# A change to a kernel

A Trainium2 kernel in Tile. Each change is traced through the code before it is run; then its result is given, and at the end why.

## The inputs

From the reference program:

~~~python
D_MODEL = 2048
BATCH = 1
SEQ = 256
DEPTH = 1
ATT_HEAD_DIM = 64
ATT_Q_HEADS = 16
ATT_KV_HEADS = 4
ATT_GROUP = ATT_Q_HEADS // ATT_KV_HEADS
WINDOW = 128
ATT_BLOCK = WINDOW
ATT_WIDTH = ATT_Q_HEADS * ATT_HEAD_DIM
KV_WIDTH = ATT_KV_HEADS * ATT_HEAD_DIM
POOL_WINDOWS = (2, 4, 8, 16)
POOL_GROUPS = len(POOL_WINDOWS)
POOL_WIDTH = D_MODEL // 2
POOL_GROUP_DIM = POOL_WIDTH // POOL_GROUPS
D_INNER = D_MODEL
SSM_HEAD_DIM = 64
SSM_HEADS = D_INNER // SSM_HEAD_DIM
SSM_GROUPS = 4
HEADS_PER_GROUP = SSM_HEADS // SSM_GROUPS
D_STATE = 128
CONV_K = 4
CHUNK = 128
CONV_CH = D_INNER + 2 * SSM_GROUPS * D_STATE
N_BRANCH = 3
D_FF = -(-8 * D_MODEL // (3 * 256)) * 256
EPS = 1e-6
IN_WIDTHS = (ATT_WIDTH, KV_WIDTH, KV_WIDTH, POOL_WIDTH, D_INNER, CONV_CH, SSM_HEADS, N_BRANCH * D_MODEL)
IN_COLS = sum(IN_WIDTHS)
kernel_name = 'hybrid_gated_swa_pool_ssd_block'
_drawn_inputs = setup_inputs
def setup_inputs(seed: int = 0) -> dict:
    key = jax.random.key(seed)
    ks = jax.random.split(key, 24)
    f32 = jnp.float32
    def nrm(k, shape, scale):
        return jax.random.normal(k, shape, f32) * scale
    dt0 = jnp.exp(jax.random.uniform(ks[6], (DEPTH, SSM_HEADS), f32, np.log(1e-3), np.log(1e-1)))
    dt_bias = dt0 + jnp.log(-jnp.expm1(-dt0))
    a_log = jnp.log(jax.random.uniform(ks[7], (DEPTH, SSM_HEADS), f32, 1.0, 16.0))
    return {
        'x': nrm(ks[0], (BATCH, SEQ, D_MODEL), 1.0),
        'ln1_w': 1.0 + nrm(ks[1], (DEPTH, D_MODEL), 0.05),
        'w_in': nrm(ks[2], (DEPTH, D_MODEL, IN_COLS), D_MODEL ** -0.5),
        'attn_sink': nrm(ks[3], (DEPTH, ATT_Q_HEADS), 0.5),
        'conv_w': nrm(ks[4], (DEPTH, CONV_K, CONV_CH), CONV_K ** -0.5),
        'conv_b': nrm(ks[5], (DEPTH, CONV_CH), 0.02),
        'dt_bias': dt_bias,
        'a_log': a_log,
        'd_skip': 1.0 + nrm(ks[8], (DEPTH, SSM_HEADS), 0.1),
        'ssm_norm_w': 1.0 + nrm(ks[9], (DEPTH, D_INNER), 0.05),
        'pool_w': nrm(ks[10], (DEPTH, POOL_GROUPS, POOL_GROUP_DIM, POOL_GROUP_DIM), POOL_GROUP_DIM ** -0.5),
        'pool_scale': 1.0 + nrm(ks[11], (DEPTH, POOL_WIDTH), 0.1),
        'w_attn_br': nrm(ks[12], (DEPTH, ATT_WIDTH, D_MODEL), ATT_WIDTH ** -0.5),
        'w_pool_br': nrm(ks[13], (DEPTH, POOL_WIDTH, D_MODEL), POOL_WIDTH ** -0.5),
        'w_ssm_br': nrm(ks[14], (DEPTH, D_INNER, D_MODEL), D_INNER ** -0.5),
        'w_out': nrm(ks[15], (DEPTH, D_MODEL, D_MODEL), D_MODEL ** -0.5),
        'ln2_w': 1.0 + nrm(ks[16], (DEPTH, D_MODEL), 0.05),
        'w_gate_up': nrm(ks[17], (DEPTH, D_MODEL, 2 * D_FF), D_MODEL ** -0.5),
        'w_down': nrm(ks[18], (DEPTH, D_FF, D_MODEL), D_FF ** -0.5),
        'final_w': 1.0 + nrm(ks[19], (D_MODEL,), 0.05),
    }
def setup_inputs(seed=0):
    import zlib
    import numpy as np
    out = dict(_drawn_inputs(seed))
    spreads = {}
    factors = {'attn_sink': 8.0, 'conv_b': 4.188}
    for name, (base, spread) in spreads.items():
        noise = np.random.default_rng([zlib.crc32(name.encode()), seed]).standard_normal(out[name].shape)
        drawn = base * np.exp(spread * noise) if base else spread * noise
        out[name] = __import__('jax').numpy.asarray(drawn.astype(out[name].dtype))
    for name, factor in factors.items():
        out[name] = (out[name] * factor).astype(out[name].dtype)
    return out
~~~

## The kernel

This version passes the check below. Lines that stand in the diff are not repeated here, as marked.

~~~python
# ... lines 1 to 3 stand in the diff
import concourse.tile as tile
from concourse import mybir
from concourse._compat import with_exitstack
F32 = mybir.dt.float32
F32R = mybir.dt.float32r
AF = mybir.ActivationFunctionType
ALU = mybir.AluOpType
AX = mybir.AxisListType
P = 128
D = 2048
SEQ = 256
T = SEQ // P
EPS = 1e-6
KD = D // P
HD = 64
KVH = 4
QG = 4
C_Q = 0
C_K = 1024
C_V = 1280
C_U = 1536
C_Z = 2560
C_XBC = 4608
C_DT = 7680
C_G = 7712
NB = 512
POOL_WINDOWS = (2, 4, 8, 16)
PADW = 16
SSM_HEADS = 32
GROUPS = 4
HPG = 8
DFF = 5632
FB = DFF // NB
FF_HALVES = (range(0, 6), range(6, FB))
NEG = -1e30
K_ID = 0
K_LE = 128
K_GT = 256
K_MC = 384
K_MP = 512
K_IV = 640
K_N = K_IV + 4 * PADW
def constants():
    c = np.zeros((P, K_N), np.float32)
    r = np.arange(P)
    c[:, K_ID:K_ID + P] = np.eye(P)
    c[:, K_LE:K_LE + P] = r[:, None] <= r[None, :]
    c[:, K_GT:K_GT + P] = r[:, None] > r[None, :]
    c[:, K_MC:K_MC + P] = np.where(r[None, :] > r[:, None], 0.0, NEG)
    c[:, K_MP:K_MP + P] = np.where(r[None, :] <= r[:, None], 0.0, NEG)
    for g, w in enumerate(POOL_WINDOWS):
        n = np.minimum(np.arange(PADW) + 1, w).astype(np.float32)
        c[:, K_IV + g * PADW:K_IV + (g + 1) * PADW] = np.float32(1.0) / n
    return c
@with_exitstack
def hybrid_block(ctx: ExitStack, tc: tile.TileContext, ins, out):
    nc = tc.nc
    pe, dve, act, pool, sp = nc.tensor, nc.vector, nc.scalar, nc.gpsimd, nc.sync
    const = ctx.enter_context(tc.tile_pool(name="const", bufs=1))
    wpool = ctx.enter_context(tc.tile_pool(name="wpool", bufs=1))
    work = ctx.enter_context(tc.tile_pool(name="work", bufs=1))
    small = ctx.enter_context(tc.tile_pool(name="small", bufs=1))
    ps_acc = ctx.enter_context(tc.tile_pool(name="ps_acc", bufs=4, space=bass.MemoryType.PSUM))
# ... lines 67 to 75 stand in the diff
        return small.tile([P, *shape], F32, tag=name, name=name, bufs=bufs)
    def acc():
        return ps_acc.tile([P, NB], F32, tag="acc", name="acc")
    def tr():
        return ps_tr.tile([P, NB], F32, tag="tr", name="tr")
    def sm():
        return ps_sm.tile([P, NB], F32, tag="sm", name="sm")
    def bc(ap, shape):
# ... lines 84 to 89 stand in the diff
            dve.tensor_tensor(lo, src, hi.bitcast(F32), ALU.subtract)
        else:
            act.activation(hi, src, AF.Copy, scale=scale)
            dve.scalar_tensor_tensor(lo, src, scale, hi.bitcast(F32), ALU.mult, ALU.subtract)
    def weights(loads, shape):
        raw = wpool.tile([P, *shape], F32, tag="raw", name="raw", bufs=3)
        for to, src in loads:
            sp.dma_start(to(raw), src)
        n, cols = shape
        parts = []
        for h in range(2):
            a, b = h * (n // 2), (h + 1) * (n // 2)
            hi = wpool.tile([P, b - a, cols], F32R, tag="whi", name="whi", bufs=4)
            lo = wpool.tile([P, b - a, cols], F32R, tag="wlo", name="wlo", bufs=4)
            split(raw[:, a:b], hi, lo)
            parts.append((a, b, hi, lo))
        return parts
    def rows(w, k0, n, c0, cols):
        return w[k0 * P:(k0 + n) * P, c0:c0 + cols].rearrange("(k p) c -> p k c", p=P)
    class Parts:
        def __init__(self, n, name):
            self.t = [
                (k4([4, SEQ], F32R, f"{name}_hi"), k4([4, SEQ], F32R, f"{name}_lo")) for _ in range(n // 4)
            ]
        def hi(self, k):
            return self.t[k // 4][0][:, k % 4, :]
        def lo(self, k):
            return self.t[k // 4][1][:, k % 4, :]
# ... lines 118 to 138 stand in the diff
    def channels_block(a, loads_of):
        accs = [acc() for _ in range(2)]
        for i in range(0, KD, 8):
            for s, e, hi, lo in weights(loads_of(i), [8, 256]):
                for j in range(e - s):
# ... lines 144 to 191 stand in the diff
        dve.tensor_tensor(q, q, v, ALU.mult)
        dve.tensor_scalar(q, q, -0.5, 1.5, ALU.mult, ALU.add)
        dve.tensor_tensor(r, r, q, ALU.mult)
        return r
    def transposed(block, k0, dst, scale=None):
        for kk in range(0, 4, 2):
            p = tr().rearrange("p (k s) -> p k s", k=2)
            for k in range(2):
                for t in range(T):
                    pe.transpose(
                        p[:, k, t * P:(t + 1) * P], block[:, t, (kk + k) * P:(kk + k + 1) * P], ident
                    )
            if scale is None:
                hi, lo = dst.two(k0 + kk)
                split(p, hi, lo)
            else:
# ... lines 208 to 215 stand in the diff
                act.activation(junk, xs4[j][:, t, :], AF.Square, accum_out=ss1[:, t, j:j + 1])
            else:
# ... lines 218 to 271 stand in the diff
    s2 = tiny(hs, "sp_s2", 1)
    pl = tiny(hs, "sp_p", 1)
    dt = tiny(hs, "dt", 1)
    dve.scalar_tensor_tensor(e_, dt_in, -1.0, dt_in, ALU.mult, ALU.min)
    act.activation(e_, e_, AF.Exp)
    dve.tensor_scalar(s_, e_, 2.0, None, ALU.add)
    dve.reciprocal(s_, s_)
    dve.tensor_tensor(s_, s_, e_, ALU.mult)
    dve.tensor_tensor(s2, s_, s_, ALU.mult)
    top = 19
    dve.tensor_scalar(pl, s2, 2.0 / top, 2.0 / (top - 2), ALU.mult, ALU.add)
    for m in range(top - 4, 0, -2):
        dve.tensor_tensor(pl, pl, s2, ALU.mult)
        dve.tensor_scalar(pl, pl, 2.0 / m, None, ALU.add)
    dve.tensor_tensor(pl, pl, s_, ALU.mult)
    dve.scalar_tensor_tensor(dt, dt_in, 0.0, pl, ALU.max, ALU.add)
    ea = const.tile([P, SSM_HEADS], F32, name="ea")
    act.activation(ea, heads[:, 1, :], AF.Exp)
    dta = tiny(hs, "dta", 1)
    dve.scalar_tensor_tensor(dta, dt, -1.0, ea.unsqueeze(1).broadcast_to([P, *hs]), ALU.mult, ALU.mult)
    dta_hi = small.tile([P, *hs], F32R, tag="dta_hi", name="dta_hi", bufs=1)
    dta_lo = tiny(hs, "dta_lo", 1)
    dve.tensor_copy(dta_hi, dta)
    dve.tensor_tensor(dta_lo, dta, dta_hi.bitcast(F32), ALU.subtract)
    cs = sm()
    pe.matmul(cs[:, :SSM_HEADS], lhsT=le, rhs=dta[:, 1, :], start=True, stop=True)
    pe.matmul(
        cs[:, SSM_HEADS:2 * SSM_HEADS], lhsT=cst[:, K_GT:K_GT + P], rhs=dta[:, 0, :], start=True, stop=True
    )
# ... lines 301 to 326 stand in the diff
                dve.tensor_tensor(
                    S[:, h0:h0 + nh, :],
                    p[:, :nh * w].rearrange("p (h k) -> p h k", h=nh),
                    mask.unsqueeze(1).broadcast_to([P, nh, w]),
                    ALU.add,
                )
            nm = tiny([QG], "nm")
            den = tiny([QG], "den")
            es = tiny([QG], "es")
            dve.tensor_reduce(nm, S, AX.X, ALU.max, negate=True)
            dve.tensor_tensor(nm, nm, nsink[:, 4 * j:4 * j + 4], ALU.min)
            dve.tensor_tensor(es, sink[:, 4 * j:4 * j + 4], nm, ALU.add)
            for i in range(QG):
                act.activation(
                    S[:, i, :], S[:, i, :], AF.Exp, bias=nm[:, i:i + 1], accum_out=den[:, i:i + 1]
                )
            act.activation(es, es, AF.Exp)
# ... lines 344 to 389 stand in the diff
            dve.tensor_tensor(
                d,
                le.unsqueeze(1).broadcast_to([P, HPG, P]),
                bc((part.bitcast(F32) if part.dtype == F32R else part)[:, c, g * HPG:(g + 1) * HPG], [P, HPG, P]),
# ... lines 394 to 462 stand in the diff
                dve.tensor_tensor(sg[:, t, :], a, sg[:, t, :], ALU.mult)
                pool.tensor_tensor(m4[j][:, t, :], m4[j][:, t, :], sg[:, t, :], ALU.add)
# ... lines 465 to 479 stand in the diff
        mx = k2([2, SEQ], F32, "mx")
        sv = src[:, :, PADW:]
        dve.scalar_tensor_tensor(mx, sv, 1.0 / win, U[:, :, PADW:], ALU.mult, ALU.subtract)
        fx = tiny([2, PADW], "fx")
        iv = cst[:, K_IV + g * PADW:K_IV + (g + 1) * PADW].unsqueeze(1).broadcast_to([P, 2, PADW])
        dve.tensor_tensor(fx, sv[:, :, :PADW], iv, ALU.mult)
        dve.tensor_tensor(mx[:, :, :PADW], fx, U[:, :, PADW:2 * PADW], ALU.subtract)
        hi, lo = k2([2, SEQ], F32R, "mx_hi"), k2([2, SEQ], F32R, "mx_lo")
        split(mx, hi, lo)
        mixed.append((hi, lo))
    sg_pool = [gate(1, 0)]
    po = Parts(8, "po")
    pw = ins["pool_w"][0].rearrange("g (c p) d -> p (g c) d", p=P)
    for s, e, whi, wlo in weights([(lambda r: r[:, :, :], pw)], [8, 256]):
        for g in range(s // 2, e // 2):
            mhi, mlo = mixed[g]
            p = sm().rearrange("p (k s) -> p k s", k=2)
            for d in range(2):
# ... lines 498 to 506 stand in the diff
    for j in range(4):
        if j:
# ... lines 509 to 545 stand in the diff
        transposed(x2[j], 4 * j, x2p, lambda k: vcol("ln2_w", k))
    ssum2 = tiny([T], "ssum2", 1)
# ... lines 548 to 589 stand in the diff
    "final_w",
]
def kernel(**inputs):
    import concourse.bacc as bacc
    from concourse.bass_utils import run_bass_kernel_spmd
    nc = bacc.Bacc("TRN2", target_bir_lowering=False, num_devices=1)
    arrays, aps = {}, {}
    given = {name: np.ascontiguousarray(inputs[name]) for name in _INS}
    given["cst"] = constants()
    for name, a in given.items():
        arrays[f"in_{name}_dram"] = a
        aps[name] = nc.dram_tensor(f"in_{name}_dram", a.shape, mybir.dt.from_np(a.dtype), kind="ExternalInput").ap()
    out = nc.dram_tensor("out_0_dram", (1, SEQ, D), F32, kind="ExternalOutput").ap()
    with tile.TileContext(nc) as tc:
        hybrid_block(tc, aps, out)
    r = run_bass_kernel_spmd(nc, [arrays], core_ids=[0])
    return r.results[0]["out_0_dram"]
~~~

## The check

Each version is built for the chip and then run in the instruction-level simulator with its race detector on. The run must end, and the outputs must be finite and agree with the reference within bounds. A version can fail by a data race, a semaphore race, a deadlock, NaN or inf, wrong values, a read of memory that it has not written, or a refusal by the build. The simulator fills memory that was never written with NaN and refuses most reads of bytes that still belong to an earlier tile. Tile gives a tile its slot at its first write; tiles of one tag take their slots in the order in which the code first writes them, while other ready work may be reordered; a deadlock over slots is found when the kernel is built.

## Change 1, to the kernel above

~~~diff
--- before.py
+++ after.py
@@ -1,3 +1,4 @@
+from collections import deque
 from contextlib import ExitStack
 import numpy as np
 import concourse.bass as bass
@@ -67,9 +68,9 @@
     ps_tr = ctx.enter_context(tc.tile_pool(name="ps_tr", bufs=2, space=bass.MemoryType.PSUM))
     ps_sm = ctx.enter_context(tc.tile_pool(name="ps_sm", bufs=2, space=bass.MemoryType.PSUM))
     def k4(shape, dt=F32, name="k4"):
-        return work.tile([P, *shape], dt, tag="k4", name=name, bufs=26)
-    def k2(shape, dt=F32, name="k2"):
-        return work.tile([P, *shape], dt, tag="k2", name=name, bufs=6)
+        return work.tile([P, *shape], dt, tag="k4", name=name, bufs=25)
+    def k2(shape, dt=F32, name="k2", tag="k2", bufs=6):
+        return work.tile([P, *shape], dt, tag=tag, name=name, bufs=bufs)
     def k1(shape, dt=F32, name="k1", tag="k1", bufs=6):
         return work.tile([P, *shape], dt, tag=tag, name=name, bufs=bufs)
     def tiny(shape, name, bufs=2):
@@ -84,6 +85,10 @@
         while ap.ndim < len(shape):
             ap = ap.unsqueeze(ap.ndim)
         return ap.broadcast_to(shape)
+    tasks = deque()
+    def side(n=1):
+        for _ in range(min(n, len(tasks))):
+            tasks.popleft()()
     def split(src, hi, lo, scale=None):
         if scale is None:
             act.copy(hi, src)
@@ -118,21 +123,27 @@
         def two(self, k):
             hi, lo = self.t[k // 4]
             return hi[:, k % 4:k % 4 + 2, :], lo[:, k % 4:k % 4 + 2, :]
-    def tokens_block(a, ks, loads_of, cols):
-        ks = list(ks)
+    def three(o, xh, xl, yh, yl, first, last):
+        pe.matmul(o, lhsT=xh, rhs=yh, start=first, stop=False)
+        pe.matmul(o, lhsT=xh, rhs=yl, start=False, stop=False)
+        pe.matmul(o, lhsT=xl, rhs=yh, start=False, stop=last)
+    def tokens_block(a, nk, loads_of, cols, before=None):
         accs = [acc() for _ in range(T)]
-        first, last = ks[0], ks[-1]
-        for i in range(0, len(ks), 4):
-            n = min(4, len(ks) - i)
+        step = 8 if cols <= 256 else 4
+        for i in range(0, nk, step):
+            n = min(step, nk - i)
+            if before is not None:
+                before(i)
             for s, e, hi, lo in weights(loads_of(i, n), [n, cols]):
                 for t in range(T):
                     tok = slice(t * P, (t + 1) * P)
                     for j in range(e - s):
-                        k = ks[i + s + j]
-                        o = accs[t][:, :cols]
-                        pe.matmul(o, lhsT=a.hi(k)[:, tok], rhs=hi[:, j, :], start=k == first, stop=False)
-                        pe.matmul(o, lhsT=a.hi(k)[:, tok], rhs=lo[:, j, :], start=False, stop=False)
-                        pe.matmul(o, lhsT=a.lo(k)[:, tok], rhs=hi[:, j, :], start=False, stop=k == last)
+                        k = i + s + j
+                        three(
+                            accs[t][:, :cols], a.hi(k)[:, tok], a.lo(k)[:, tok], hi[:, j, :], lo[:, j, :],
+                            k == 0, k == nk - 1,
+                        )
+                side()
         return accs
     def plain_loads(w, k0, c0, cols):
         return lambda i, n: [(lambda r: r[:, :, :], rows(w, k0 + i, n, c0, cols))]
@@ -144,48 +155,48 @@
                     k = i + s + j
                     for c in range(2):
                         wh, wl = hi[:, j, c * P:(c + 1) * P], lo[:, j, c * P:(c + 1) * P]
-                        o = accs[c][:, :SEQ]
-                        pe.matmul(o, lhsT=wh, rhs=a.hi(k), start=k == 0, stop=False)
-                        pe.matmul(o, lhsT=wl, rhs=a.hi(k), start=False, stop=False)
-                        pe.matmul(o, lhsT=wh, rhs=a.lo(k), start=False, stop=k == KD - 1)
+                        three(accs[c][:, :SEQ], wh, wl, a.hi(k), a.lo(k), k == 0, k == KD - 1)
+                side()
         return accs
     def plain_loads_c(w, c0):
         return lambda i: [(lambda r: r[:, :, :], rows(w, i, 8, c0, 256))]
     w_in = ins["w_in"][0]
     x_in = ins["x"][0].rearrange("(t p) c -> p t c", p=P)
-    xs4 = []
-    for j in range(4):
-        xj = k4([T, NB], F32, "x")
-        sp.dma_start(xj, x_in[:, :, j * NB:(j + 1) * NB])
-        xs4.append(xj)
+    ones = const.tile([P, P], F32, name="ones")
+    pool.memset(ones, 1.0)
+    warm = sm()
+    for _ in range(9):
+        pe.matmul(warm[:, :P], lhsT=ones, rhs=ones, start=True, stop=True)
     cst = const.tile([P, K_N], F32, name="cst")
-    sp.dma_start(cst[:, :P], ins["cst"][:, :P])
+    xs4 = [k4([T, NB], F32, "x") for _ in range(4)]
+    vec = k2([2, P], F32, name="vec")
+    act.dma_start(cst[:, :P], ins["cst"][:, :P])
+    sp.dma_start(xs4[0], x_in[:, :, 0:NB])
     ident = cst[:, K_ID:K_ID + P]
-    vec = const.tile([P, 2, P], F32, name="vec")
     r0 = 0
     VEC = {}
     for name, n in (("ln1_w", 16), ("ln2_w", 16), ("ssm_norm_w", 16), ("pool_scale", 8), ("conv_b", 24)):
-        sp.dma_start(vec[r0:r0 + n, 0, :], ins[name][0].rearrange("(a c) -> a c", c=P))
+        act.dma_start(vec[r0:r0 + n, 0, :], ins[name][0].rearrange("(a c) -> a c", c=P))
         VEC[name] = r0
         r0 += n
     n_vec = r0
-    sp.dma_start(vec[:96, 1, :], ins["conv_w"][0].rearrange("k (a c) -> (k a) c", c=P))
-    vt = tr()
-    pe.transpose(vt[:, :n_vec], vec[:n_vec, 0, :], ident[:n_vec, :n_vec])
-    pe.transpose(vt[:, P:P + 96], vec[:96, 1, :], ident[:96, :96])
+    act.dma_start(vec[:96, 1, :], ins["conv_w"][0].rearrange("k (a c) -> (k a) c", c=P))
+    for j in range(1, 4):
+        act.dma_start(xs4[j], x_in[:, :, j * NB:(j + 1) * NB])
     vecs = const.tile([P, n_vec + 96], F32, name="vecs")
-    dve.tensor_copy(vecs[:, :n_vec], vt[:, :n_vec])
-    dve.tensor_copy(vecs[:, n_vec:], vt[:, P:P + 96])
+    vt = sm()
+    pe.transpose(vt[:, :16], vec[:16, 0, :], ident[:16, :16])
+    dve.tensor_copy(vecs[:, :16], vt[:, :16])
     def vcol(name, i):
         return vecs[:, VEC[name] + i:VEC[name] + i + 1]
     def convw(tap, i):
         c = n_vec + tap * 24 + i
         return vecs[:, c:c + 1]
-    def rsqrt(ss, n, shape, name):
+    def rsqrt(ss, n, shape, name, more=EPS):
         v = tiny(shape, f"{name}_v", 1)
         r = tiny(shape, f"{name}_r", 1)
         q = tiny(shape, f"{name}_q", 1)
-        dve.tensor_scalar(v, ss, 1.0 / n, EPS, ALU.mult, ALU.add)
+        dve.tensor_scalar(v, ss, 1.0 / n, more, ALU.mult, ALU.add)
         act.activation(r, v, AF.Sqrt)
         dve.reciprocal(r, r)
         dve.tensor_tensor(q, r, r, ALU.mult)
@@ -208,8 +219,10 @@
                 for k in range(2):
                     kt = k0 + kk + k
                     split(p[:, k, :], dst.hi(kt), dst.lo(kt), scale(kt))
+    h = Parts(KD, "h")
     ss1 = tiny([T, 4], "ss1", 1)
-    for j in range(4):
+    def h_chunk(j):
+        transposed(xs4[j], 4 * j, h, lambda k: vcol("ln1_w", k))
         for t in range(T):
             junk = k2([NB], F32, "junk")
             if t:
@@ -218,54 +231,57 @@
                 dve.scalar_tensor_tensor(
                     junk, xs4[j][:, t, :], 1.0, xs4[j][:, t, :], ALU.mult, ALU.mult, accum_out=ss1[:, t, j:j + 1]
                 )
-    ssum1 = tiny([T], "ssum1", 1)
-    dve.tensor_reduce(ssum1, ss1, AX.X, ALU.add)
-    rstd1 = rsqrt(ssum1, D, [T], "rs1")
-    h = Parts(KD, "h")
-    for j in range(4):
-        for t in range(T):
-            dve.tensor_scalar(xs4[j][:, t, :], xs4[j][:, t, :], rstd1[:, t:t + 1], None, ALU.mult)
-        transposed(xs4[j], 4 * j, h, lambda k: vcol("ln1_w", k))
-    sp.dma_start(cst[:, P:], ins["cst"][:, P:])
     le = cst[:, K_LE:K_LE + P]
     heads = const.tile([P, 3, SSM_HEADS], F32, name="heads")
-    for i, name in enumerate(("dt_bias", "a_log", "d_skip")):
-        sp.dma_start(heads[:, i, :], ins[name][0].partition_broadcast(P))
     sink = const.tile([P, 16], F32, name="sink")
-    sp.dma_start(sink, ins["attn_sink"][0].partition_broadcast(P))
     nsink = const.tile([P, 16], F32, name="nsink")
-    dve.tensor_scalar(nsink, sink, -1.0, None, ALU.mult)
     gt_r = const.tile([P, P], F32R, name="gt_r")
-    dve.tensor_copy(gt_r, cst[:, K_GT:K_GT + P])
-    qT = []
-    for b in (0, 2, 8, 10):
-        def q_loads(i, b=b):
-            return [
-                (lambda r, n=n: r[:, :, n * HD:(n + 1) * HD], rows(w_in, i, 8, C_Q + head * HD, HD))
-                for n, head in enumerate((b, b + 4, b + 1, b + 5))
-            ]
-        for c, a in enumerate(channels_block(h, q_loads)):
-            q = k1([SEQ], F32, "qT", "tk", 10)
-            act.mul(q, a[:, :SEQ], HD ** -0.5)
-            qT.append(q)
-    q_at = {}
-    for i, b in enumerate((0, 1, 2, 3, 8, 9, 10, 11)):
-        q_at[b], q_at[b + 4] = (i, 0), (i, 1)
-    kT = []
-    for a in channels_block(h, plain_loads_c(w_in, C_K)):
-        kt_ = k1([SEQ], F32, "kT", "tk", 10)
-        dve.tensor_copy(kt_, a[:, :SEQ])
-        kT.append(kt_)
+    rst = const.tile([P, SEQ], F32, name="rst")
     def vdt_loads(i, n):
         return [
             (lambda r: r[:, :, 0:256], rows(w_in, i, n, C_V, 256)),
             (lambda r: r[:, :, 256:288], rows(w_in, i, n, C_DT, 32)),
         ]
+    vdt = tokens_block(h, KD, vdt_loads, 288, lambda i: h_chunk(i // 4))
+    ssum1 = tiny([T], "ssum1", 1)
+    dve.tensor_reduce(ssum1, ss1, AX.X, ALU.add)
+    rstd1 = rsqrt(ssum1, D, [T], "rs1")
+    diag = k2([T, P], F32, "diag")
+    for t in range(T):
+        dve.tensor_scalar(diag[:, t, :], ident, rstd1[:, t:t + 1], None, ALU.mult)
+    rp = sm()
+    pe.matmul(rp[:, :SEQ], lhsT=ones, rhs=diag.rearrange("p a b -> p (a b)"), start=True, stop=True)
+    dve.tensor_copy(rst, rp[:, :SEQ])
+    for i, name in enumerate(("dt_bias", "a_log", "d_skip")):
+        act.dma_start(heads[:, i, :], ins[name][0].partition_broadcast(P))
+    act.dma_start(sink, ins["attn_sink"][0].partition_broadcast(P))
+    act.dma_start(cst[:, P:], ins["cst"][:, P:])
+    dve.tensor_scalar(nsink, sink, -1.0, None, ALU.mult)
+    dve.tensor_copy(gt_r, cst[:, K_GT:K_GT + P])
     v = work.tile([P, T, 256], F32, tag="v", name="v", bufs=1)
     dt_in = tiny([T, SSM_HEADS], "dt_in", 1)
-    for t, a in enumerate(tokens_block(h, range(KD), vdt_loads, 288)):
-        act.copy(v[:, t, :], a[:, 0:256])
-        dve.tensor_tensor(dt_in[:, t, :], a[:, 256:288], heads[:, 0, :], ALU.add)
+    for t, a in enumerate(vdt):
+        act.mul(v[:, t, :], a[:, 0:256], rstd1[:, t:t + 1])
+        dve.scalar_tensor_tensor(
+            dt_in[:, t, :], a[:, 256:288], rstd1[:, t:t + 1], heads[:, 0, :], ALU.mult, ALU.add
+        )
+    kT = [k1([SEQ], F32, "kT", "tk", 16) for _ in range(KVH)]
+    qT = [k1([SEQ], F32, "qT", "tk", 16) for _ in range(8)]
+    for c, a in enumerate(channels_block(h, plain_loads_c(w_in, C_K))):
+        for n in range(2):
+            half = slice(n * HD, (n + 1) * HD)
+            for to in range(2):
+                dve.tensor_tensor(
+                    kT[2 * c + n][to * HD:(to + 1) * HD, :], a[half, :SEQ], rst[half, :], ALU.mult
+                )
+    vt2 = sm()
+    pe.transpose(vt2[:, :n_vec], vec[:n_vec, 0, :], ident[:n_vec, :n_vec])
+    pe.transpose(vt2[:, P:P + 96], vec[:96, 1, :], ident[:96, :96])
+    dve.tensor_copy(vecs[:, 16:n_vec], vt2[:, 16:n_vec])
+    dve.tensor_copy(vecs[:, n_vec:], vt2[:, P:P + 96])
+    for b in range(4):
+        for c, a in enumerate(channels_block(h, plain_loads_c(w_in, C_Q + 256 * b))):
+            dve.scalar_tensor_tensor(qT[2 * b + c], a[:, :SEQ], HD ** -0.5, rst, ALU.mult, ALU.mult)
     hs = [T, SSM_HEADS]
     e_ = tiny(hs, "sp_e", 1)
     s_ = tiny(hs, "sp_s", 1)
@@ -301,26 +317,25 @@
     dec = tiny([2, SSM_HEADS], "dec", 1)
     act.activation(dec.rearrange("p a b -> p (a b)"), cs[:, :2 * SSM_HEADS], AF.Exp)
     att = Parts(8, "att")
-    for j in range(KVH):
-        kp = slice((j % 2) * HD, (j % 2 + 1) * HD)
-        o = sm()
-        ov = o.rearrange("p (i s) -> p i s", i=2)
+    att_s, att_p = {}, {}
+    def att_scores(j):
         for n in range(T):
             nk = n + 1
             keys = slice(0, SEQ) if n else slice(0, P)
             w = nk * P
             S = k4([QG, w], F32, "S")
+            att_s[j, n] = S
             mask = cst[:, K_MC:K_MC + SEQ] if n else cst[:, K_MP:K_MP + P]
             for h0 in range(0, QG, 4 // nk):
                 nh = 4 // nk
                 p = tr()
                 for i in range(nh):
-                    ti, half = q_at[4 * j + h0 + i]
-                    assert half == j % 2
+                    head = 4 * j + h0 + i
+                    half = slice((head % 2) * HD, (head % 2 + 1) * HD)
                     pe.matmul(
                         p[:, i * w:(i + 1) * w],
-                        lhsT=qT[ti][kp, n * P:(n + 1) * P],
-                        rhs=kT[j // 2][kp, keys],
+                        lhsT=qT[head // 2][half, n * P:(n + 1) * P],
+                        rhs=kT[j][half, keys],
                         start=True,
                         stop=True,
                     )
@@ -344,46 +359,54 @@
             dve.tensor_tensor(den, den, es, ALU.add)
             dve.reciprocal(den, den)
             dve.tensor_tensor(S, S, bc(den, [P, QG, w]), ALU.mult)
-            pts = []
-            for s in range(nk):
-                p = tr()
-                for i in range(QG):
-                    pe.transpose(p[:, i * P:(i + 1) * P], S[:, i, s * P:(s + 1) * P], ident)
-                pt = k2([QG, P], F32, "pt")
-                (act.copy if s else dve.tensor_copy)(pt.rearrange("p a b -> p (a b)"), p)
-                pts.append(pt.rearrange("p (i two) q -> p two i q", two=2))
+    def att_turn(j, n):
+        for s in range(n + 1):
+            p = tr()
+            for i in range(QG):
+                pe.transpose(p[:, i * P:(i + 1) * P], att_s[j, n][:, i, s * P:(s + 1) * P], ident)
+            pt = k2([QG, P], F32, "pt")
+            (act.copy if s else dve.tensor_copy)(pt.rearrange("p a b -> p (a b)"), p)
+            att_p[j, n, s] = pt.rearrange("p (i two) q -> p two i q", two=2)
+    def att_values(j):
+        o = sm()
+        ov = o.rearrange("p (i s) -> p i s", i=2)
+        for n in range(T):
             for par in range(2):
-                for s in range(nk):
+                for s in range(n + 1):
                     pe.matmul(
                         ov[par * HD:(par + 1) * HD, :, n * P:(n + 1) * P],
                         lhsT=v[:, s, j * HD:(j + 1) * HD],
-                        rhs=pts[s][:, par],
+                        rhs=att_p[j, n, s][:, par],
                         start=s == 0,
-                        stop=s == nk - 1,
+                        stop=s == n,
                     )
         hi, lo = att.two(2 * j)
         split(ov, hi, lo)
+    tasks.append(lambda: att_scores(0))
+    for j in range(KVH):
+        if j + 1 < KVH:
+            tasks.append(lambda j=j: att_scores(j + 1))
+        tasks.append(lambda j=j: (att_turn(j, 0), att_turn(j, 1)))
+        tasks.append(lambda j=j: att_values(j))
     def conv(a, ci, dst):
-        c = k1([SEQ], F32, "cv", "cv", 3)
-        act.activation(c, a[:, :SEQ], AF.Identity, scale=convw(3, ci), bias=vcol("conv_b", ci))
+        x = k1([SEQ], F32, "cx", "cv", 4)
+        c = k1([SEQ], F32, "cv", "cv", 4)
+        dve.tensor_tensor(x, a[:, :SEQ], rst, ALU.mult)
+        act.activation(c, x, AF.Identity, scale=convw(3, ci), bias=vcol("conv_b", ci))
         for tap in (2, 1, 0):
             d = 3 - tap
             dve.scalar_tensor_tensor(
-                c[:, d:], a[:, :SEQ - d], convw(tap, ci), c[:, d:], ALU.mult, ALU.add
+                c[:, d:], x[:, :SEQ - d], convw(tap, ci), c[:, d:], ALU.mult, ALU.add
             )
         act.activation(dst, c, AF.Silu)
     BT, CT = [], []
     for b in range(4):
         for c, a in enumerate(channels_block(h, plain_loads_c(w_in, C_XBC + D + 256 * b))):
-            d = k1([SEQ], F32, "bcT", "tk", 10)
+            d = k1([SEQ], F32, "bcT", "tk", 16)
             conv(a, 16 + 2 * b + c, d)
             (BT if b < 2 else CT).append(d)
-    def chunk_mix(c, g):
-        tok = slice(c * P, (c + 1) * P)
-        p = sm()
-        pe.matmul(p[:, :P], lhsT=BT[g][:, tok], rhs=CT[g][:, tok], start=True, stop=True)
-        cb = k1([P], F32, "cb", "cb", 2)
-        dve.tensor_tensor(cb, p[:, :P], le, ALU.mult)
+    mix = {}
+    def mix_decays(c, g):
         dd = []
         for part in (dta_hi, dta_lo):
             d = k4([HPG, P], F32R, "dd")
@@ -394,69 +417,91 @@
                 ALU.mult,
             )
             dd.append(d)
+        mix[c, g] = dd
+    def mix_product(c, g):
+        tok = slice(c * P, (c + 1) * P)
+        p = sm()
+        pe.matmul(p[:, :P], lhsT=BT[g][:, tok], rhs=CT[g][:, tok], start=True, stop=True)
+        cb = k1([P], F32, "cb", "cb", 2)
+        dve.tensor_tensor(cb, p[:, :P], le, ALU.mult)
         mt = k4([HPG, P], F32, "mt")
         for hh in range(0, HPG, 4):
             p = sm()
-            for i, d in enumerate(dd):
+            for i, d in enumerate(mix[c, g]):
                 pe.matmul(p, lhsT=gt_r, rhs=d[:, hh:hh + 4, :], start=i == 0, stop=i == 1)
             m_ = mt[:, hh:hh + 4, :]
             act.activation(m_, p.rearrange("p (a b) -> p a b", a=4), AF.Exp)
             dve.tensor_tensor(m_, m_, cb.unsqueeze(1).broadcast_to([P, 4, P]), ALU.mult)
-        return mt
-    p = tr()
-    for g in range(GROUPS):
-        pe.transpose(p[:, g * P:(g + 1) * P], BT[g][:, :P], ident)
-    bnat = k2([GROUPS, P], F32, "bnat")
-    act.copy(bnat.rearrange("p a b -> p (a b)"), p)
+        mix[c, g] = mt
+    bnat = k2([GROUPS, P], F32, "bnat", "bnat", 1)
+    def b_turn():
+        p = tr()
+        for g in range(GROUPS):
+            pe.transpose(p[:, g * P:(g + 1) * P], BT[g][:, :P], ident)
+        act.copy(bnat.rearrange("p a b -> p (a b)"), p)
     ys = []
     hv = [P, HPG, HD]
+    xdts, sts = {}, {}
+    def heads_of(ap):
+        return ap.rearrange("p (h d) -> p h d", h=HPG)
+    def ssd_turn(c, g, xT):
+        y = ys[g]
+        p = tr()
+        for i in range(4):
+            pe.transpose(p[:, i * P:(i + 1) * P], xT[i][:, c * P:(c + 1) * P], ident)
+        yv = heads_of(y[:, c, :])
+        act.copy(y[:, c, :], p)
+        xdt = xdts[c, g] = k2([HPG, HD], F32, "xdt")
+        dve.tensor_tensor(xdt, yv, bc(dt[:, c, g * HPG:(g + 1) * HPG], hv), ALU.mult)
+        pool.tensor_tensor(yv, yv, bc(heads[:, 2, g * HPG:(g + 1) * HPG], hv), ALU.mult)
+    def ssd_diag(c, g):
+        p = sm()
+        xdt, mt = xdts[c, g], mix[c, g]
+        for i in range(HPG):
+            pe.matmul(p[:, i * HD:(i + 1) * HD], lhsT=mt[:, i, :], rhs=xdt[:, i, :], start=True, stop=True)
+        dve.tensor_tensor(ys[g][:, c, :], p, ys[g][:, c, :], ALU.add)
+        if c == 0:
+            dve.tensor_tensor(xdt, xdt, bc(dec[:, 1, g * HPG:(g + 1) * HPG], hv), ALU.mult)
+    def ssd_state(g):
+        p = sm()
+        pe.matmul(p, lhsT=bnat[:, g, :], rhs=xdts[0, g].rearrange("p a b -> p (a b)"), start=True, stop=True)
+        st = sts[g] = k2([NB], F32, "st")
+        act.copy(st, p)
+    def ssd_off(g):
+        p = sm()
+        pe.matmul(p, lhsT=CT[g][:, P:], rhs=sts[g], start=True, stop=True)
+        off = k2([HPG, HD], F32, "off")
+        dve.tensor_tensor(off, heads_of(p), bc(dec[:, 0, g * HPG:(g + 1) * HPG], hv), ALU.mult)
+        yv = heads_of(ys[g][:, 1, :])
+        pool.tensor_tensor(yv, yv, off, ALU.add)
+    tasks.append(b_turn)
     for g in range(GROUPS):
-        hsl = slice(g * HPG, (g + 1) * HPG)
+        for c in range(T):
+            tasks.append(lambda c=c, g=g: mix_decays(c, g))
+            tasks.append(lambda c=c, g=g: mix_product(c, g))
         xT = []
         for b in range(2):
             for c, a in enumerate(channels_block(h, plain_loads_c(w_in, C_XBC + 512 * g + 256 * b))):
                 d = k1([SEQ], F32, "xT", "xT", 4)
                 conv(a, 4 * g + 2 * b + c, d)
                 xT.append(d)
-        y = k4([T, NB], F32, "y")
-        ys.append(y)
-        st = None
+        ys.append(k4([T, NB], F32, "y"))
         for c in range(T):
-            p = tr()
-            for i in range(4):
-                pe.transpose(p[:, i * P:(i + 1) * P], xT[i][:, c * P:(c + 1) * P], ident)
-            pv = p.rearrange("p (h d) -> p h d", h=HPG)
-            yv = y[:, c, :].rearrange("p (h d) -> p h d", h=HPG)
-            act.copy(y[:, c, :], p)
-            xdt = k2([HPG, HD], F32, "xdt")
-            dve.tensor_tensor(xdt, yv, bc(dt[:, c, hsl], hv), ALU.mult)
-            pool.tensor_tensor(yv, yv, bc(heads[:, 2, hsl], hv), ALU.mult)
-            mt = chunk_mix(c, g)
-            p = sm()
-            for i in range(HPG):
-                pe.matmul(p[:, i * HD:(i + 1) * HD], lhsT=mt[:, i, :], rhs=xdt[:, i, :], start=True, stop=True)
-            dve.tensor_tensor(y[:, c, :], p, y[:, c, :], ALU.add)
-            if c == 0:
-                dve.tensor_tensor(xdt, xdt, bc(dec[:, 1, hsl], hv), ALU.mult)
-                p = sm()
-                pe.matmul(p, lhsT=bnat[:, g, :], rhs=xdt.rearrange("p a b -> p (a b)"), start=True, stop=True)
-                st = k2([NB], F32, "st")
-                act.copy(st, p)
-            else:
-                p = sm()
-                pe.matmul(p, lhsT=CT[g][:, c * P:(c + 1) * P], rhs=st, start=True, stop=True)
-                off = k2([HPG, HD], F32, "off")
-                dve.tensor_tensor(off, p.rearrange("p (h d) -> p h d", h=HPG), bc(dec[:, 0, hsl], hv), ALU.mult)
-                pool.tensor_tensor(yv, yv, off, ALU.add)
-    m4 = [k4([T, NB], F32, "m") for _ in range(4)]
+            tasks.append(lambda c=c, g=g, xT=xT: ssd_turn(c, g, xT))
+        tasks.append(lambda g=g: ssd_diag(0, g))
+        tasks.append(lambda g=g: (ssd_diag(1, g), ssd_state(g)))
+        tasks.append(lambda g=g: ssd_off(g))
+    m4 = []
     def gate(br, j):
         sg = k4([T, NB], F32, "sg")
-        for t, a in enumerate(tokens_block(h, range(KD), plain_loads(w_in, 0, C_G + br * D + j * NB, NB), NB)):
-            act.activation(sg[:, t, :], a, AF.Sigmoid)
+        for t, a in enumerate(tokens_block(h, KD, plain_loads(w_in, 0, C_G + br * D + j * NB, NB), NB)):
+            act.activation(sg[:, t, :], a, AF.Sigmoid, scale=rstd1[:, t:t + 1])
         return sg
     def branch(br, j, a_parts, w, sg):
+        if br == 0:
+            m4.append(k4([T, NB], F32, "m"))
         nk = w.shape[0] // P
-        for t, a in enumerate(tokens_block(a_parts, range(nk), plain_loads(w, 0, j * NB, NB), NB)):
+        for t, a in enumerate(tokens_block(a_parts, nk, plain_loads(w, 0, j * NB, NB), NB)):
             if br == 0:
                 dve.tensor_tensor(m4[j][:, t, :], a, sg[:, t, :], ALU.mult)
             else:
@@ -465,15 +510,16 @@
     for j in range(4):
         sg = gate(0, j)
         branch(0, j, att, ins["w_attn_br"][0], sg)
+    side(len(tasks))
     mixed = []
     for g, win in enumerate(POOL_WINDOWS):
-        U = work.tile([P, 2, PADW + SEQ], F32, tag="U", name="U", bufs=3)
+        U = k4([2, PADW + SEQ], F32, "U")
         pool.memset(U[:, :, :PADW], 0.0)
         for c, a in enumerate(channels_block(h, plain_loads_c(w_in, C_U + 256 * g))):
-            act.copy(U[:, c, PADW:], a[:, :SEQ])
+            dve.tensor_tensor(U[:, c, PADW:], a[:, :SEQ], rst, ALU.mult)
         src, sh = U, 1
         while sh < win:
-            s = work.tile([P, 2, PADW + SEQ], F32, tag="U", name="Us", bufs=3)
+            s = k4([2, PADW + SEQ], F32, "Us")
             lo_ = 2 * sh - 1
             pool.tensor_tensor(s[:, :, lo_:], src[:, :, lo_:], src[:, :, lo_ - sh:PADW + SEQ - sh], ALU.add)
             src, sh = s, 2 * sh
@@ -498,9 +544,7 @@
                 for c in range(2):
                     wh = whi[:, 2 * g + c - s, d * P:(d + 1) * P]
                     wl = wlo[:, 2 * g + c - s, d * P:(d + 1) * P]
-                    pe.matmul(p[:, d, :], lhsT=wh, rhs=mhi[:, c, :], start=c == 0, stop=False)
-                    pe.matmul(p[:, d, :], lhsT=wl, rhs=mhi[:, c, :], start=False, stop=False)
-                    pe.matmul(p[:, d, :], lhsT=wh, rhs=mlo[:, c, :], start=False, stop=c == 1)
+                    three(p[:, d, :], wh, wl, mhi[:, c, :], mlo[:, c, :], c == 0, c == 1)
             for d in range(2):
                 k = 2 * g + d
                 split(p[:, d, :], po.hi(k), po.lo(k), vcol("pool_scale", k))
@@ -509,37 +553,38 @@
             sg_pool.append(gate(1, j))
         branch(1, j, po, ins["w_pool_br"][0], sg_pool[j])
     ssg = tiny([T, GROUPS], "ssg", 1)
+    ssm = Parts(KD, "ssm")
     for g in range(GROUPS):
-        for t, a in enumerate(tokens_block(h, range(KD), plain_loads(w_in, 0, C_Z + g * NB, NB), NB)):
+        for t, a in enumerate(tokens_block(h, KD, plain_loads(w_in, 0, C_Z + g * NB, NB), NB)):
             sz = k2([NB], F32, "sz")
-            act.activation(sz, a, AF.Silu)
+            act.activation(sz, a, AF.Silu, scale=rstd1[:, t:t + 1])
             dve.tensor_tensor(ys[g][:, t, :], ys[g][:, t, :], sz, ALU.mult)
             junk = k2([NB], F32, "junk")
             act.activation(junk, ys[g][:, t, :], AF.Square, accum_out=ssg[:, t, g:g + 1])
-    rstd_g = rsqrt(ssg, NB, [T, GROUPS], "rsg")
-    ssm = Parts(KD, "ssm")
-    for g in range(GROUPS):
-        for t in range(T):
-            dve.tensor_scalar(ys[g][:, t, :], ys[g][:, t, :], rstd_g[:, t, g:g + 1], None, ALU.mult)
-        transposed(ys[g], 4 * g, ssm, lambda k: vcol("ssm_norm_w", k))
+        def finish(g=g):
+            rstd = rsqrt(ssg[:, :, g], NB, [T], "rsg")
+            for t in range(T):
+                dve.tensor_scalar(ys[g][:, t, :], ys[g][:, t, :], rstd[:, t:t + 1], None, ALU.mult)
+        tasks.append(finish)
+        tasks.append(lambda g=g: transposed(ys[g], 4 * g, ssm, lambda k: vcol("ssm_norm_w", k)))
     sg_ssm = [gate(2, j) for j in range(2)]
-    xr = []
+    side(len(tasks))
     for j in range(4):
         branch(2, j, ssm, ins["w_ssm_br"][0], sg_ssm[j])
         if j + 2 < 4:
             sg_ssm.append(gate(2, j + 2))
     mp = Parts(KD, "mp")
+    x2 = []
     for j in range(4):
         transposed(m4[j], 4 * j, mp)
-    x2 = []
     for j in range(4):
         xj = k4([T, NB], F32, "x2")
-        sp.dma_start(xj, x_in[:, :, j * NB:(j + 1) * NB])
+        act.dma_start(xj, x_in[:, :, j * NB:(j + 1) * NB])
         x2.append(xj)
     ss2 = tiny([T, 4], "ss2", 1)
     x2p = Parts(KD, "x2p")
     for j in range(4):
-        for t, a in enumerate(tokens_block(mp, range(KD), plain_loads(ins["w_out"][0], 0, j * NB, NB), NB)):
+        for t, a in enumerate(tokens_block(mp, KD, plain_loads(ins["w_out"][0], 0, j * NB, NB), NB)):
             dve.tensor_tensor(x2[j][:, t, :], a, x2[j][:, t, :], ALU.add)
             junk = k2([NB], F32, "junk")
             act.activation(junk, x2[j][:, t, :], AF.Square, accum_out=ss2[:, t, j:j + 1])
@@ -548,42 +593,74 @@
     dve.tensor_reduce(ssum2, ss2, AX.X, ALU.add)
     rstd2 = rsqrt(ssum2, D, [T], "rs2")
     wgu, wd = ins["w_gate_up"][0], ins["w_down"][0]
+    fw = [k1([256], F32, "fw", "tk", 16) for _ in range(8)]
+    for i, f_ in enumerate(fw):
+        act.dma_start(f_, ins["final_w"][i * 256:(i + 1) * 256].partition_broadcast(P))
     ss3 = tiny([T, 4], "ss3", 1)
+    def down(j, c0, cols, i, accs):
+        for t, a in enumerate(accs):
+            x_ = x2[j][:, t, c0:c0 + cols]
+            dve.tensor_tensor(x_, a[:, :cols], x_, ALU.add)
+            if i is not None:
+                junk = k2([cols], F32, "junk")
+                act.activation(junk, x_, AF.Square, accum_out=ss3[:, t, i:i + 1])
+                for c in range(c0, c0 + cols, 256):
+                    dve.tensor_tensor(
+                        x2[j][:, t, c:c + 256], x2[j][:, t, c:c + 256], fw[(j * NB + c) // 256], ALU.mult
+                    )
     for half in FF_HALVES:
         f = Parts(4 * len(half), "f")
         for i, b in enumerate(half):
             a_ = k4([T, NB], F32, "ff")
-            for t, a in enumerate(tokens_block(x2p, range(KD), plain_loads(wgu, 0, b * NB, NB), NB)):
+            for t, a in enumerate(tokens_block(x2p, KD, plain_loads(wgu, 0, b * NB, NB), NB)):
                 act.activation(a_[:, t, :], a, AF.Silu, scale=rstd2[:, t:t + 1])
-            for t, a in enumerate(tokens_block(x2p, range(KD), plain_loads(wgu, 0, DFF + b * NB, NB), NB)):
+            if b == FB - 1:
+                act.activation(tiny([1], "junk1"), a_[:, 1, :1], AF.Square)
+                act.activation(tiny([1], "junk1"), rstd2[:, :1], AF.Sqrt)
+            for t, a in enumerate(tokens_block(x2p, KD, plain_loads(wgu, 0, DFF + b * NB, NB), NB)):
                 dve.scalar_tensor_tensor(
                     a_[:, t, :], a, rstd2[:, t:t + 1], a_[:, t, :], ALU.mult, ALU.mult
                 )
             transposed(a_, 4 * i, f)
+        k0, nk = 4 * half[0], 4 * len(half)
+        last = half[-1] == FB - 1
+        for j in range(3 if last else 4):
+            down(j, 0, NB, j if last else None, tokens_block(f, nk, plain_loads(wd, k0, j * NB, NB), NB))
+    down(3, 0, 256, 3, tokens_block(f, nk, plain_loads(wd, k0, 3 * NB, 256), 256))
+    wl = []
+    for i in range(0, nk, 8):
+        n = min(8, nk - i)
+        raw = wpool.tile([P, n, 256], F32, tag="raw", name="raw", bufs=3)
+        sp.dma_start(raw, rows(wd, k0 + i, n, 3 * NB + 256, 256))
+        for b in range(0, n, 4):
+            hi, lo = k4([4, 256], F32R, "wl_hi"), k4([4, 256], F32R, "wl_lo")
+            split(raw[:, b:b + 4], hi, lo)
+            wl.append((hi, lo))
+    part = tiny([T], "part", 1)
+    dve.tensor_reduce(part, ss3, AX.X, ALU.add)
+    dve.tensor_scalar(part, part, 1.0 / D, EPS, ALU.mult, ALU.add)
+    out_v = out[0].rearrange("(t p) c -> p t c", p=P)
+    for t in range(T):
+        tok = slice(t * P, (t + 1) * P)
+        o = acc()[:, :256]
+        for k in range(nk):
+            hi, lo = wl[k // 4]
+            three(o, f.hi(k)[:, tok], f.lo(k)[:, tok], hi[:, k % 4, :], lo[:, k % 4, :], k == 0, k == nk - 1)
+        x_ = x2[3][:, t, 256:]
+        dve.tensor_tensor(x_, o, x_, ALU.add)
+        junk = k2([256], F32, "junk")
+        ss = tiny([1], "ss_last")
+        dve.scalar_tensor_tensor(junk, x_, 1.0, x_, ALU.mult, ALU.mult, accum_out=ss)
+        rstd = rsqrt(ss, D, [1], "rs3", part[:, t:t + 1])
         for j in range(4):
-            k0 = 4 * half[0]
-            for t, a in enumerate(
-                tokens_block(f, range(4 * len(half)), plain_loads(wd, k0, j * NB, NB), NB)
-            ):
-                dve.tensor_tensor(x2[j][:, t, :], a, x2[j][:, t, :], ALU.add)
-                if half[-1] == FB - 1:
-                    junk = k2([NB], F32, "junk")
-                    act.activation(junk, x2[j][:, t, :], AF.Square, accum_out=ss3[:, t, j:j + 1])
-    fw = [k4([T, NB], F32, "fw") for _ in range(2)]
-    for i in range(2):
-        sp.dma_start(
-            fw[i].rearrange("p a b -> p (a b)"), ins["final_w"][i * 2 * NB:(i + 1) * 2 * NB].partition_broadcast(P)
-        )
-    ssum3 = tiny([T], "ssum3", 1)
-    dve.tensor_reduce(ssum3, ss3, AX.X, ALU.add)
-    rstd3 = rsqrt(ssum3, D, [T], "rs3")
-    out_v = out[0].rearrange("(t p) c -> p t c", p=P)
-    for j in range(4):
-        for t in range(T):
-            dve.scalar_tensor_tensor(
-                x2[j][:, t, :], x2[j][:, t, :], rstd3[:, t:t + 1], fw[j // 2][:, j % 2, :], ALU.mult, ALU.mult
-            )
-        sp.dma_start(out_v[:, :, j * NB:(j + 1) * NB], x2[j])
+            if j == 3:
+                dve.scalar_tensor_tensor(x_, x_, rstd, fw[7], ALU.mult, ALU.mult)
+                act.mul(x2[j][:, t, :256], x2[j][:, t, :256], rstd)
+            elif j == 1:
+                act.mul(x2[j][:, t, :], x2[j][:, t, :], rstd)
+            else:
+                dve.tensor_scalar(x2[j][:, t, :], x2[j][:, t, :], rstd, None, ALU.mult)
+            sp.dma_start(out_v[:, t, j * NB:(j + 1) * NB], x2[j][:, t, :])
 _INS = [
     "x", "ln1_w", "w_in", "attn_sink", "conv_w", "conv_b", "dt_bias", "a_log", "d_skip", "ssm_norm_w",
     "pool_w", "pool_scale", "w_attn_br", "w_pool_br", "w_ssm_br", "w_out", "ln2_w", "w_gate_up", "w_down",
~~~

### Trace

1. Hunks in order.
- Import `deque`; tag `k4` 26→25 slots; `k2` takes tag and bufs.
- `tasks`/`side`, `three`; `tokens_block` gains `step` and `before`; both block helpers call `side()` per weight half.
- Prologue: `ones`, `warm` (ps_sm), loads on ACT, `vec` moved into tag `k2`, partial `vecs`.
- `rsqrt(more)`; `h` left unnormalised, `h_chunk`, `rst` from `diag`/`rp`; `rstd1` folded into every consumer of `h`.
- `kT`×4, `qT`×8 in `tk` (10→16 slots); `vt2`.
- Attention and SSD split into deferred tasks; `cv` 3→4; `bnat` gets its own tag; `m4` made lazily.
- `U` moved into `k4`; per-group `finish`; `fw` as 8 `tk` tiles; new tail with `wl`, `part`.

2. Space, per partition. Before, the largest `k4` tile is [2,512] fp32 = 4096 B. `U` is 2×272×4 = 2176 B, so the slot stays. Changes: `k4` −4096, tag `U` −6528, const `vec` −1024, `tk` +6144, `cv` +1024, `bnat` +2048, `ones` +512, `rst` +1024: net −896 B. Does `raw` grow? cols 256 with step 8 gives [8,256] = 8192 B, equal to [4,512]. PSUM stays 4+2+2 banks.

3. Does the `kT` write break an operand rule? `kT[..][to*HD:...] = a[half] * rst[half]`: both inputs start on the same partition, one in PSUM, one in SBUF. The Trainium skill, "VectorE: DVE Perf Modes", states that the build compares the start partitions of SBUF inputs; there is one here. A 64-partition output starting at 64 from input at 0: the page's hold model keeps input and output start quadrants apart, so they may differ; whether the builder accepts this form is not printed. Values: acc c holds kv heads 2c, 2c+1, so `kT[j]` holds head j on both halves. `qT[2b+c]` holds heads 4b+2c, 4b+2c+1, matching `qT[head // 2]`, half `head % 2`.

4. Score matmuls. `half` was fixed per j; now it follows `head % 2`. For j=0, n=0: nh=4, w=128, one tile `p = tr()`, one bank. i=0 reads partitions 0–63, i=1 64–127, i=2 0–63, i=3 64–127; all write M=128 into columns 0,128,256,384 of that bank. For n=1: nh=2, w=256, heads 0,1 in one bank, again both halves. j=3 repeats this with heads 12–15. Operand start partitions set the row tile, so neighbouring matmuls on PE come from different row tiles and hit the same bank on all four quadrants. Does any line separate them? The four are issued back to back with no wait between, and Tile gives two TensorE instructions queue order only. The Trainium skill, "PSUM — Partial Sum Buffer", states that different row tiles must not access one bank at the same time and that such writes raise the collision error. In the old code `kp`, fixed for each j, and the `assert half == j % 2` kept each `p` on one row tile; both are removed. This is a PSUM bank conflict in `att_scores(0)`.

5. When tasks run. 12 attention tasks are queued after the q blocks. Each `channels_block` calls `side()` 4 times; the BC loop gives 16 calls, so all 12 are traced there. Peak `k2`: 3 `pt` per j, consumed by the next task. `tr` and `sm` tiles are written and read inside one task, so two slots suffice. `tk`: 12 tiles plus `bcT` 1–4 fill 16; `bcT` 5 follows block b=2, whose side calls 9–12 come after `scores(3)` at call 7, the last reader of `kT`/`qT`.

6. SSD queue. g=0 queues 5 tasks and has 8 calls. Then 5 more, plus 4 mix tasks of g=1: 9 queued against 8 calls. In g=1 `turn(0,0)`, `turn(1,0)` run at calls 1–2, before the first new `xT` write (after call 4), so the 4 `xT` slots free. g=1 leaves `product(1,1)`; g=2 runs it, two turns (calls 2–3), and leaves 2; g=3 runs those and its turns at calls 3–4, still before the first `conv`. FIFO order keeps decays→product→diag. `diag(1)` precedes `state`, and `xdt[0]` is scaled after its diag matmuls. The remainder drains during `gate(0,0)`.

7. `k4` count at 25. `h` 8, `att` 4, `ys` up to 4, `mt` 2, `dd` 2: about 20–22 with `sg` and `m`. Pool phase: h8+ys4+m4 4=16 plus up to 3 `U` live, later `po` 4 and `sg`: 21. SSM: h8+m4+ys4+ssm 8+sg 2 = 26 at face value, but `ys[g]` frees after its transposed task; ssm pair g needs slots while ys[g] lives. At g=3: h8+m4+ssm8+ys1+sg0 = 22, then 16+4+2=22 and sg up to 3: 23. Tail: x2 4, f 10, wl 10 = 24, with x2p and `ff` already released. FF half 0: x2 4+x2p 8+f 12+ff 1 = 25, the same set as before and exactly fitting; half 1 starts after the first `f` is consumed.

8. First reads. `vecs[:, :16]` is written before `h_chunk` reads `ln1_w`; the rest is written through `vt2` before `conv`. `vec` holds one `k2` slot until then, leaving 5 for `junk` and `diag`. `cst[:, P:]` loads before `gt_r`, `le` and masks. `ss1` is complete after `h_chunk(3)` at i=12. `rst[p, t*128+q] = rstd1[q,t]` by ones×diag. `Us` columns below `lo_` stay unwritten; the next level reads from `lo_ - sh` = sh−1 of the new shift, which equals the previous `lo_`.

9. Accumulation. `accs[t]` are separate banks; side tasks use `tr`/`sm`. In `att_values` each group (n, par) finishes before the next `start`, and par halves sit on different quadrants.

10. Tail values. `ss3[:,t,0..2]` cover blocks 0–2, index 3 covers columns 1536–1791, squared before the `fw` multiply. `part = sum/D + EPS`, then `ss/D + part`. nk=20: loads of 8,8,4 give 5 `wl` pairs; `tokens_block` halves 4,4,2. `fw[(j*NB+c)//256]` gives 0–6, `fw[7]` the last. `rstd` tag `rs3` has one slot; t=1 waits for t=0's readers. The `Sqrt` on positive `rstd2` is harmless. The `tensor_scalar` in `rsqrt` takes an immediate plus a [P,1] pointer, a legal scalar pair.

11. Weighing. Space, slots, first reads and values close. The open build question in step 3 rests on unprinted builder behaviour and ranks lower. The fault shown by printed lines is step 4: alternating row tiles writing one PSUM bank without a wait, present for every j and n and met at the first attention task. The forecast is failure by a PSUM bank conflict.

Verdict before the run: it fails with a data race (chance of passing: 17 in 100).

### Result

The version failed with a data race.

~~~text
PsumBankConflict: PSUM bank conflict (core 0): PE WRITE(tr_1091) and the earlier PE WRITE(tr_1091) both use PSUM bank 4, partitions 0-31, and nothing orders them: the earlier instruction is PE instruction #648 and engine PE is only synchronized with PE instructions through #549. PSUM collision: two Tensor Engine matmuls from different row tiles (stationary operands at SBUF partitions 0 and 64, tiling mode 64x128) write the same PSUM bank quadrant (partitions 0-127 and 0-127) without ordering. The PE array runs different row tiles of one tiling mode concurrently; on trn2 this is NRT error 1004 (PSUM_COLLISION) at 4 or more fp32 columns per matmul and silently wrong sums at 1-2 columns.
Prior Instruction I-1092 :  PE Matmult out=[dt.float32@tr_1091_set:[[512, 128], [1, 128]]] in=[dt.float32@kT_384_set:[[256, 64], [1, 128]], dt.float32@qT_388_set:[[256, 64], [1, 128]]] start_tensor_calc=True stop_tensor_calc=True tile_size=(64, 128) tile_position=(0, 0) 
Current Instruction I-1093 :  PE Matmult out=[dt.float32@tr_1091_set+128:[[512, 128], [1, 128]]] in=[dt.float32@kT_384_set+16384:[[256, 64], [1, 128]], dt.float32@qT_388_set+16384:[[256, 64], [1, 128]]] start_tensor_calc=True stop_tensor_calc=True tile_size=(64, 128) tile_position=(64, 0) 
~~~

## Trying a fix

Step 4 found this fault. Instructions I-1092 and I-1093 are heads 0 and 1 of `att_scores(0)` at n=0: columns 0 and 128 of `tr_1091`, PSUM bank 4, row tiles 0 and 64. A repair can give each bank heads of one parity; two per `tr()` tile do so without a wait.

~~~diff
--- before.py
+++ after.py
@@ -327,10 +327,10 @@
             att_s[j, n] = S
             mask = cst[:, K_MC:K_MC + SEQ] if n else cst[:, K_MP:K_MP + P]
-            for h0 in range(0, QG, 4 // nk):
-                nh = 4 // nk
+            for par in range(2):
+                nh = QG // 2
                 p = tr()
                 for i in range(nh):
-                    head = 4 * j + h0 + i
-                    half = slice((head % 2) * HD, (head % 2 + 1) * HD)
+                    head = 4 * j + 2 * i + par
+                    half = slice(par * HD, (par + 1) * HD)
                     pe.matmul(
                         p[:, i * w:(i + 1) * w],
@@ -341,5 +341,5 @@
                     )
                 dve.tensor_tensor(
-                    S[:, h0:h0 + nh, :],
+                    S.rearrange("p (i two) k -> p two i k", two=2)[:, par],
                     p[:, :nh * w].rearrange("p (h k) -> p h k", h=nh),
                     mask.unsqueeze(1).broadcast_to([P, nh, w]),
~~~

Each `tr()` tile now takes heads `par` and `par + 2` of the group, both from one 64-partition half, and the two halves use different banks; a bank is written again only after its `dve` read. Width is 256 or 512 columns, within a bank. The strided view puts each head back at its own index of `S`. The n=0 case takes two `tr` tiles instead of one, within the two slots. The main risk is a later fault that the first hid, in the SSD queue or the new tail. Chance of passing: 79 in 100.

The patched version passed the check.

The run confirms the regrouping by parity: the check ends clean, though the patched version was not run on a chip. The patch cures the fault, since each score tile now takes one row tile, and keeps every part of the change. It adds no wait between the matmuls of one tile; at n=0 it takes two `tr()` tiles and two DVE adds instead of one each. No run tested the other hunks alone.

## Why change 1 failed

The deciding rule is in the message and in the Trainium skill, "PSUM — Partial Sum Buffer": different row tiles of one tiling mode must not write one bank × quadrant unsynchronised, whatever the columns. Before the change, `kp`, fixed for each `j`, kept each `p` on one row tile. The chip would be harmed: the same page measured error 1004 at 4 or more fp32 columns, and these matmuls write 128 or 256 (chip not run).

The trace in hindsight. Step 4 decided it, by the cause that the message reports. Step 7 is false at "At g=3: h8+m4+ssm8+ys1+sg0 = 22": the terms add to 21. Its "sg0" holds, since `gate(2, 0)` first writes its `sg` after the `tokens_block` call in which those tasks run, so the conclusion stands. Step 5 is false at "`scores(3)` at call 7": in queue order it is the eighth task, at call 8, which is still before calls 9–12. The patched version keeps those lines, which settles the 25 slots and step 3's doubt about the partition-shifted `kT` write for the build and simulator only. Step 2 summed differences, not a total, and left out the tiles of the `small` pool.

To carry over. When a change alters which SBUF partitions the operands of matmuls with K of at most 64 start on, list for each PSUM tile the start partitions of the matmuls that write it. Matmuls from different row tiles of one tiling mode that would write one bank and quadrant need separate PSUM tiles, or a wait or an explicit drain between them, even when their columns are disjoint.
